# A change to a kernel

A Trainium2 kernel in Tile. Each change is traced through the code before it is run; then its result is given, and at the end why.

## The inputs

From the reference program:

~~~python
D_MODEL = 1024
BATCH = 1
SEQ = 512
DEPTH = 2
N_MEM = 256
HEAD_DIM = 64
N_MEM_HEADS = 4
MEM_WIDTH = N_MEM_HEADS * HEAD_DIM
CONV_WIDTH = D_MODEL - MEM_WIDTH
CONV_K = 3
N_Q_HEADS = CONV_WIDTH // HEAD_DIM
N_KV_HEADS = 4
GROUP = N_Q_HEADS // N_KV_HEADS
Q_WIDTH = N_Q_HEADS * HEAD_DIM
KV_WIDTH = N_KV_HEADS * HEAD_DIM
A_PROJ = 3 * CONV_WIDTH + MEM_WIDTH
B_PROJ = Q_WIDTH + MEM_WIDTH
WINDOW = 128
BLOCK = 128
REL_BUCKETS = 32
REL_MAX_DIST = 128
D_FF = ((8 * D_MODEL + 3 * 256 - 1) // (3 * 256)) * 256
N_A = DEPTH // 2
N_B = DEPTH - N_A
EPS = 1e-5
DEPTH_2 = 1
NSA_HEADS = 8
NSA_KV_GROUPS = 2
NSA_HEAD_DIM = 64
NSA_WIDTH = NSA_HEADS * NSA_HEAD_DIM
NSA_KV_WIDTH = NSA_KV_GROUPS * NSA_HEAD_DIM
CMP_LEN = 32
CMP_STRIDE = 16
CMP_HIDDEN = 256
SEL_BLOCK = 64
SEL_TOPN = 16
WINDOW_2 = 512
Q_BLOCK = 128
ROPE_THETA = 500000.0
ROPE_DIM = NSA_HEAD_DIM // 4
RET_HEADS = 4
RET_QK_DIM = 128
RET_V_DIM = 256
RET_QK_WIDTH = RET_HEADS * RET_QK_DIM
RET_CHUNK = 128
def setup_inputs(seed=0):
    out = dict(first_inputs(seed))
    for name, value in second_inputs(seed + 1).items():
        if name != "x":
            out[name + "_2"] = value
    return out
def setup_inputs(seed=0):
    import zlib
    import numpy as np
    out = dict(_drawn_inputs(seed))
    spreads = {}
    factors = {'kv_norm': 4.045,
     'b_sinks': 6.336,
     'mem_norm': 7.334,
     'b_nsa_gate_2': 8.0,
     'cmp_pe_k_2': 64.0,
     'cmp_pe_v_2': 8.0}
    for name, (base, spread) in spreads.items():
        noise = np.random.default_rng([zlib.crc32(name.encode()), seed]).standard_normal(out[name].shape)
        drawn = base * np.exp(spread * noise) if base else spread * noise
        out[name] = __import__('jax').numpy.asarray(drawn.astype(out[name].dtype))
    for name, factor in factors.items():
        out[name] = (out[name] * factor).astype(out[name].dtype)
    return out
~~~

## The kernel

This version passes the check below. Parts that the changes do not touch are left out, as marked.

~~~python
from contextlib import ExitStack
import numpy as np
import concourse.bass as bass
import concourse.tile as tile
from concourse import mybir
F32 = mybir.dt.float32
F32R = mybir.dt.float32r
I32 = mybir.dt.int32
AF = mybir.ActivationFunctionType
ALU = mybir.AluOpType
AX = mybir.AxisListType
PSUM = bass.MemoryType.PSUM
DRAM = bass.MemoryType.DRAM
S = 512
D = 1024
NC8 = 8
# ... lines 17 to 38 stand in the diff
    def slot(self, tag, dtype=F32, shape=(128, 512), name="s"):
        return self.sl.tile(list(shape), dtype, name=self.nm(name), tag=tag, bufs=self.bufs[tag])
    def small(self, n, dtype=F32, name="m"):
        return self.sm.tile([128, n], dtype, name=self.nm(name), tag=f"{name}{n}")
    def psum(self, tag, shape=(128, 512)):
        return self.psp.tile(list(shape), F32, name=self.nm(tag), tag=tag, bufs=self.pbufs[tag])
    def const(self, name, shape, dtype=F32):
        return self.cst.tile(list(shape), dtype, name=name)
    def copy(self, out, in_, scale=1.0):
        self.nc.scalar.activation(out, in_, AF.Copy, scale=scale)
    def mul(self, out, a, b, eng=None):
        (eng or self.nc.vector).tensor_tensor(out, a, b, op=ALU.mult)
    def stt(self, out, a, s, b, op0, op1, eng=None):
        (eng or self.nc.vector).scalar_tensor_tensor(out, a, s, b, op0=op0, op1=op1)
    def lo_of(self, out, x, hi, scale=None):
        if scale is None:
            self.nc.vector.tensor_tensor(out, x, hi.bitcast(F32), op=ALU.subtract)
        else:
            self.stt(out, x, scale, hi.bitcast(F32), ALU.mult, ALU.subtract)
    def split_one(self, x, tag, scale=None, n=256, name="s"):
        t = self.slot(tag, F32R, (128, KWORDS) if tag == "v" else (128, 512), name)
        hi, lo = t[:, :n], t[:, n:2 * n]
        self.copy(hi, x, 1.0 if scale is None else scale)
        self.lo_of(lo, x, hi, scale)
        return hi, lo
    def split(self, x, tag, scale=None, n=512, name="s"):
        hi = self.slot(tag, F32R, name=name + "h")
        lo = self.slot(tag, F32R, name=name + "l")
        self.copy(hi[:, :n], x, 1.0 if scale is None else scale)
        self.lo_of(lo[:, :n], x, hi[:, :n], scale)
        return hi, lo
    def weights(self, src, nk, nn, parts=1):
        nc, n = self.nc, nk * nn
        raw = self.wp.tile([128, 1120], F32, name=self.nm("wr"), tag="wr", bufs=self.wbufs["wr"])
        hi = self.wp.tile([128, WMAX], F32R, name=self.nm("wh"), tag="wh", bufs=self.wbufs["wh"])
        lo = self.wp.tile([128, WMAX], F32R, name=self.nm("wl"), tag="wl", bufs=self.wbufs["wl"])
        step = n // parts
        for s in (slice(a, a + step) for a in range(0, n, step)):
            nc.sync.dma_start(raw[:, s], src[:, s] if parts > 1 else src)
        for s in (slice(a, a + step) for a in range(0, n, step)):
            self.copy(hi[:, s], raw[:, s])
            self.lo_of(lo[:, s], raw[:, s], hi[:, s])
        v = lambda t: t[:, :n].rearrange("p (k c) -> p k c", k=nk)
        return v(hi), v(lo)
    def mm3(self, ps, ah, al, bh, bl, start, stop):
        mm = self.nc.tensor.matmul
        mm(ps, ah, bh, start=start, stop=False)
        mm(ps, ah, bl, start=False, stop=False)
        mm(ps, al, bh, start=False, stop=stop)
    def proj(self, ps, src, rhs, w=None, order=None):
        n = ps.shape[1]
        wh, wl = w or self.weights(src, len(rhs), 128)
# ... lines 91 to 94 left out
    def proj_tok(self, src, rhs, nn, ntb, done, nk=4, tag=("pp",)):
        units = [self.weights(src[:, j], nk, nn) for j in range(len(rhs) // nk)]
        mm = self.nc.tensor.matmul
        for tb in range(ntb):
            ps = self.psum(tag[tb % len(tag)])[:, :nn]
            for k, (ah, al) in enumerate(rhs):
                wh, wl = (u[:, k % nk] for u in units[k // nk])
# ... lines 102 to 106 left out
    def square_sum(self, chunks, n=512, first=False, gain2=None, tags=("sa", "s")):
# ... lines 108 to 110 left out
        last = len(chunks) - 1
# ... lines 112 to 125 left out
    def token_mean(self, acc, n, eps, div):
        nt = n // 128
        ps = self.psum("tp")[:, :2 * nt].rearrange("p (t c) -> p t c", c=2)
# ... lines 129 to 131 left out
        self.nc.vector.tensor_scalar(v, ps[:, :, 0], 1.0 / div, eps, op0=ALU.mult, op1=ALU.add)
        return v
    def rsqrt(self, v):
        nc, n = self.nc, v.shape[1]
        b = self.small(n, I32, "ri")
        nc.vector.tensor_scalar(b, v.bitcast(I32), 1, None, op0=ALU.logical_shift_right)
        nc.vector.tensor_scalar(b, b, -1, 0x5F3759DF, op0=ALU.mult, op1=ALU.add)
        y = b.bitcast(F32)
        for _ in range(3):
            t, z = self.small(n, name="rt"), self.small(n, name="rz")
# ... lines 142 to 144 left out
    def newton(self, z, t, y, v):
        self.stt(t, y, -0.5, y, ALU.mult, ALU.mult)
        self.mul(t, t, v)
        self.stt(z, t, 1.5, y, ALU.add, ALU.mult)
    def spread(self, rs, name):
        nc, nt = self.nc, rs.shape[1]
        dg = self.slot("s", name="dg")
        for t in range(nt):
            nc.vector.tensor_scalar(dg[:, t * 128:t * 128 + 128], self.ident, rs[:, t:t + 1], None, op0=ALU.mult)
        ps = self.psum("tp")
        n = nt * 128
        nc.tensor.matmul(ps[:, :n], self.ones, dg[:, :n], start=True, stop=True)
        r = self.const(name, [128, n]) if n < 512 else self.slot("R", name=name)
        self.copy(r, ps[:, :n])
        return r
    def gained(self, chunks, gain, tags=("h",) * 8):
        return [self.split(x, tags[c], gain[:, c:c + 1], name="g") for c, x in enumerate(chunks)]
    def stack_q(self, x):
        n = x.shape[1]
        e, o = (self.slot("q", F32R, name="q") for _ in range(2))
        lo = lambda out, a, b: self.nc.vector.tensor_tensor(out, a, b.bitcast(F32), op=ALU.subtract)
        self.copy(e[:64, :n], x[:64])
        self.copy(o[64:, :n], x[64:])
        lo(e[64:, :n], x[:64], e[:64, :n])
        lo(o[:64, :n], x[64:], o[64:, :n])
        return e[:, :n], o[:, :n]
    def stack_k(self, x, packed=False, tag="b"):
        n = x.shape[1]
        lo = lambda out, a, b: self.nc.vector.tensor_tensor(out, a, b.bitcast(F32), op=ALU.subtract)
        res = []
        for i in range(2):
            me, other = slice(64 * i, 64 * i + 64), slice(64 - 64 * i, 128 - 64 * i)
            h = self.slot(tag, F32R, name="kh")
            l = h[:, n:] if packed else self.slot(tag, F32R, name="kl")
            self.copy(h[me, :n], x[me])
            self.copy(h[other, :n], x[me])
            lo(l[me, :n], x[me], h[me, :n])
            lo(l[other, :n], x[me], h[me, :n])
            res.append((h[:, :n], l[:, :n]))
        return res
# ... lines 185 to 199 stand in the diff
            self.nc.tensor.transpose(ps[:, c:c + 128], src, self.ident)
        return ps
    def split_p(self, x):
        n = x.shape[1]
        if n <= 256:
# ... lines 205 to 235 stand in the diff
        nc.sync.dma_start(self.x[0], T["x"][:, 0])
        self.h0 = self.gained(self.x[:1], self.gain(0))
        self.w0 = [self.weights(T["a_w_in"][i], 8, 128, 2) for i in (0, 12)]
        for c in range(1, 8):
            nc.sync.dma_start(self.x[c], T["x"][:, c])
        self.conv = self.const("conv", [128, 18])
        nc.scalar.dma_start(self.conv, T["conv"])
        self.sink = self.const("sink", [128, 12])
        nc.scalar.dma_start(self.sink, T["b_sinks"].to_broadcast([128, 12]))
        self.negsink = self.const("negsink", [128, 12])
# ... lines 246 to 248 left out
    def bias_loads(self):
        rel, hot = self.small(12), self.slot("s")
# ... lines 251 to 253 left out
    def bias_tables(self, loaded):
        nc, T = self.nc, self.T
        rel, hot = loaded
        ps = self.psum("po")
        nc.tensor.matmul(ps[:12, :384], rel[:32], hot[:32, :384], start=True, stop=True)
        msk, row = self.slot("t"), self.slot("t")
        nc.gpsimd.dma_start(msk[:12, :384], T["bandmask"].to_broadcast([12, 384]))
        nc.vector.tensor_tensor(row[:12, :384], ps[:12, :384], msk[:12, :384], op=ALU.add)
# ... lines 262 to 264 left out
        nc.gpsimd.dma_start(d2, d1.rearrange("h x -> (h x)").unsqueeze(0).to_broadcast([128, 12 * 384]))
        self.band = d2
    def bias(self, pair):
        b = self.slot("s", name="bias").rearrange("p (h k) -> p h k", h=2)
        a = self.band[:, :]
        self.nc.gpsimd.dma_start(b, bass.AP(a.tensor, a.offset + 127 + 768 * pair, [[12 * 384 - 1, 128], [384, 2], [1, 256]]))
        return b
    def mem_rows(self, tag="pb"):
# ... lines 273 to 278 left out
        if self.mrs is None:
            acc = self.square_sum(chunks, 256, True, tags=("pa", "pa"))
            self.mrs = self.keep(self.rsqrt(self.token_mean(acc, 256, 1e-5, 1024.0)), "mrs")
            self.mR = self.spread(self.mrs, "mR")
        g = self.gain(5)
        return [self.split_one(x, tag, g[:, c:c + 1], name="gm") for c, x in enumerate(chunks)]
    def mem_kv(self, layer):
        nc, T = self.nc, self.T
        gm = self.mem_rows()
        ks = []
        for b in range(2):
            ps = self.psum("lg")[:, :256]
            self.proj(ps, T["w_mem_k"][layer, b], gm)
            kk = self.slot("t", name="mk")[:, :256]
            self.mul(kk, ps, self.mR)
# ... lines 294 to 317 stand in the diff
                for qp in range(2):
                    lg = self.psum("lg", (128, 2, 256))
                    for j in range(2):
                        qb = 2 * qp + j
                        self.logits(lg[:, j], qs[h][:, qb * 128:qb * 128 + 128], ks[h])
                    nm, den, r = (self.small(2, name=n) for n in ("nm", "den", "rec"))
                    nc.vector.tensor_reduce(nm, lg, op=ALU.max, axis=AX.X, negate=True)
                    p = self.slot("pa", name="p").rearrange("p (j k) -> p j k", j=2)
                    for j in range(2):
                        nc.scalar.activation(p[:, j], lg[:, j], AF.Exp, bias=nm[:, j:j + 1], accum_out=den[:, j:j + 1])
                    nc.vector.reciprocal(r, den)
                    for j in range(2):
                        self.scaled(p[:, j], r[:, j:j + 1])
# ... lines 331 to 341 stand in the diff
        self.proj(ps, src, h)
        q = self.slot("t", name="qs")
        self.stt(q, ps, 0.125, R, ALU.mult, ALU.mult)
        if rope:
            q = rope(q)
        return q
    def residual(self, src, ys, order=range(8)):
        for c in range(8):
            ps = self.psum("lg" if c & 2 else "pp")
            self.proj(ps, src[c], ys, order=order)
            self.nc.vector.tensor_tensor(self.x[c], self.x[c], ps, op=ALU.add)
    def norm_row(self, eps, name, first=False):
        acc = self.square_sum(self.x, first=first)
        rs = self.rsqrt(self.token_mean(acc, 512, eps, 1024.0))
        return rs, self.spread(rs, name)
    def keep(self, t, name):
        k = self.const(name, list(t.shape))
        self.nc.vector.tensor_copy(k, t)
        return k
    def conv_block(self, c, h, R, tag, w=(None, None), banks=("pp", "pp", "lg")):
        nc, w_in = self.nc, self.T["a_w_in"]
        tap = lambda i: self.conv[:, 3 * c + i:3 * c + i + 1]
        pu, pc, pb = (self.psum(b) for b in banks)
        self.proj(pu, w_in[c], h, w[0])
        u = self.slot("t", name="u")
        self.mul(u, pu, R)
        self.proj(pc, w_in[12 + c], h, w[1])
        v = self.slot("t", name="v")
        self.mul(v, pc, R)
        self.mul(v, v, u, nc.gpsimd)
        y = self.slot("t", name="y")
        nc.vector.tensor_scalar(y, v, tap(2), None, op0=ALU.mult)
        self.stt(y[:, 1:], v[:, :511], tap(1), y[:, 1:], ALU.mult, ALU.add)
        self.stt(y[:, 2:], v[:, :510], tap(0), y[:, 2:], ALU.mult, ALU.add)
        self.proj(pb, w_in[6 + c], h)
        b = self.slot("t", name="b")
        self.mul(b, pb, R)
        self.mul(y, y, b, nc.gpsimd)
        return self.split(y, tag, name="y")
    def layer_a(self):
        nc, T = self.nc, self.T
        h = self.h0 + self.gained(self.x[1:], self.gain(0)[:, 1:])
        _, R = self.norm_row(1e-5, "Ra", True)
        ys = [self.conv_block(0, h, R, "b", self.w0)]
        ys.append(self.conv_block(1, h, R, "b", banks=("lg", "lg", "po")))
        ks, vs = self.mem_kv(0)
# ... lines 388 to 390 left out
        ym = self.mem_attention(qs, ks, vs)
        for c in range(2, 6):
            ys.append(self.conv_block(c, h, R, "pb"))
        self.residual(T["a_w_out"], ys + ym)
    def ffn(self, layer, between=None):
        nc, T = self.nc, self.T
        h = self.gained(self.x, self.gain(2 + layer))
        R = None
        tags = ["b"] * 4 + ["pb"] * 4, ["b"] * 4 + ["pa"] * 3, ["v"] * 4 + ["q"] * 2 + ["pb"]
        for g, (f0, f1) in enumerate(FFG):
# ... lines 401 to 403 left out
            for f in range(f0, f1):
                pg = self.psum("pp")
                self.proj(pg, T["w_gate"][layer, f], h)
                if R is None:
                    _, R = self.norm_row(1e-5, f"Rf{layer}")
                z = self.slot("t", name="z")
                self.mul(z, pg, R)
                nc.scalar.activation(z, z, AF.Silu)
                pu = self.psum("lg")
                self.proj(pu, T["w_up"][layer, f], h)
                u = self.slot("t", name="u")
                self.mul(u, pu, R)
                self.mul(u, u, z, nc.gpsimd)
                tag = tags[g][f - f0]
                act.append(self.split_one(u, tag, n=512, name="act") if tag == "v" else self.split(u, tag, name="act"))
            for c in range(8):
                ps = self.psum("po" if c % 3 == 2 else "tp")
                self.proj(ps, T["w_down"][layer, c][:, f0 * 128:f1 * 128], act)
                nc.vector.tensor_tensor(self.x[c], self.x[c], ps, op=ALU.add)
    def layer_b(self):
        nc, T = self.nc, self.T
        hk = self.gained(self.x, self.gain(4), ["pa"] * 3 + ["pb"] * 5)
        rs, R = self.norm_row(1e-5, "Rb")
        rs = self.keep(rs, "rsb")
# ... lines 428 to 430 left out
            nc.gpsimd.dma_start(xd[c], self.x[c])
        ks = []
        for b in range(2):
            ps = self.psum("pp")
            self.proj(ps, T["w_kv_k"][b], hk)
            kk = self.slot("t", name="k")
            self.mul(kk, ps, R)
# ... lines 438 to 448 stand in the diff
        for b in range(2):
            qs += self.stack_q(self.queries(T["b_w_q"][6 + b], h, R))
        ym = self.mem_attention(qs, mk, mv)
        ys = []
# ... lines 453 to 468 stand in the diff
        p = []
        for qp in range(2):
            lg = self.psum("lg", (128, 2, 256))
            t = self.slot("pa", name="p").rearrange("p (j k) -> p j k", j=2)
            for j in range(2):
                qb = 2 * qp + j
                k0 = max(qb - 1, 0) * 128
                self.logits(lg[:, j], q[:, qb * 128:qb * 128 + 128], [a[:, k0:k0 + 256] for a in ks[kv]])
                n = 256 if qb else 128
                nc.vector.tensor_tensor_reduce(t[:, j, :n], lg[:, j, :n], bias[:, 256 - n:], -1.0, self.negsink[:, hd:hd + 1],
                                               ALU.add, ALU.min, nm[:, qb:qb + 1])
                nc.scalar.activation(t[:, j, :n], t[:, j, :n], AF.Exp, bias=nm[:, qb:qb + 1], scale=-1.0, accum_out=den[:, qb:qb + 1])
                p.append(t[:, j, :n])
        nc.scalar.activation(es, nm, AF.Exp, bias=self.sink[:, hd:hd + 1])
        nc.vector.tensor_tensor(es, es, den, op=ALU.add)
# ... lines 484 to 498 stand in the diff
        a, b = self.slot("s", name="ra"), self.slot("s", name="rb")
        self.mul(a, x, cos, nc.gpsimd)
        if shuffle:
            nc.vector.stream_shuffle(b, x, [i ^ 8 if i < 16 else i for i in range(32)])
            self.mul(b, b, sin)
        else:
            self.mul(b[:64], x[64:], sin[64:])
            self.mul(b[64:], x[:64], sin[:64])
        nc.vector.tensor_tensor(a, a, b, op=ALU.add)
# ... lines 508 to 512 left out
    def silu(self, ps, R, tag):
        z = self.halfsilu_pre(ps, R)
        t = self.slot(tag, name="sz")
        self.nc.scalar.activation(t, z, AF.Tanh)
        self.stt(t, t, 1.0, z, ALU.add, ALU.mult)
        return t
    def compress(self, kT, j):
        nc, T = self.nc, self.T
        pe = self.small(32)
        nc.gpsimd.dma_start(pe, T["cmp_pe"][j])
        fl = [self.slot("pb", name="flat")[:, :496].rearrange("p (l c) -> p l c", l=8) for _ in range(2)]
        for half in range(2):
            for par in range(2):
                for g in range(2):
                    src = kT[64 * g:64 * g + 64]
                    first = 16 * half + par
                    a = src[:, first:first + 1]
# ... lines 530 to 552 stand in the diff
        nc.scalar.activation(s, s, AF.Tanh, scale=0.7978845608028654)
        self.stt(s, s, 1.0, x, ALU.add, ALU.mult)
        tp = self.psum("tp")
        hid = self.slot("b", name="hid")[:, :128].rearrange("p (k g c) -> p k g c", k=2, g=2)
        nc.vector.memset(hid[:, :, :, 31:], 0.0)
        for k in range(2):
            nc.tensor.transpose(tp[:, k * 64:k * 64 + 62], s[:, k * 128:k * 128 + 128], self.ident[:62, :62])
        self.copy(hid[:, :, :, :31], tp[:, :128].rearrange("p (k g) -> p k g", k=2)[:, :, :62].rearrange("p k (g c) -> p k g c", g=2), 0.5)
# ... lines 561 to 563 left out
    def compressed_k(self, hw):
        nc = self.nc
        mm = nc.tensor.matmul
        hid, w2 = hw
        ps = self.psum("tp")[:, :64]
        for k in range(2):
            mm(ps, w2[:, k], hid[:, k].rearrange("p g c -> p (g c)"), start=k == 0, stop=k == 1)
        self.kc = []
        for g in range(2):
            t = self.const(f"kc{g}", [128, 64])
# ... lines 574 to 576 left out
            self.kc.append(t)
    def compressed_v(self, hw):
        nc = self.nc
        mm = nc.tensor.matmul
        hid, w2 = hw
        self.vc = []
        for g in range(2):
            rep = self.slot("b", name="rep")[:, :256].rearrange("p (k r c) -> p k r c", k=2, r=4)
            for k in range(2):
                nc.vector.tensor_copy(rep[:, k], hid[:, k, g].unsqueeze(1).to_broadcast([128, 4, 32]))
            ps = self.psum("tp")[:, :64]
# ... lines 588 to 599 stand in the diff
        nc = self.nc
        lg = self.psum("lg", (128, 4, 4, 32))
        for i in range(2):
            for qb in range(4):
                nc.tensor.matmul(lg[:, qb, 2 * i:2 * i + 2].rearrange("p h c -> p (h c)"), qpair[i][:, qb * 128:qb * 128 + 128],
                                 self.kc[g], start=True, stop=True)
        p = self.slot("pa", name="pc").rearrange("p (q h c) -> p q h c", q=4, h=4)
        nc.vector.tensor_tensor(p, lg, self.cmask.rearrange("p (q c) -> p q c", q=4).unsqueeze(2).to_broadcast([128, 4, 4, 32]), op=ALU.add)
        m, den = self.small(16), self.small(16)
        m3, den3 = (a.rearrange("p (q h) -> p q h", q=4) for a in (m, den))
        nc.vector.tensor_reduce(m3, p, op=ALU.max, axis=AX.X)
        nc.vector.tensor_scalar(m, m, -1.0e20, None, op0=ALU.max)
        nc.vector.tensor_tensor(p, p, m3.unsqueeze(3).to_broadcast([128, 4, 4, 32]), op=ALU.subtract)
        nc.scalar.activation(p, p, AF.Exp)
        nc.vector.tensor_reduce(den3, p, op=ALU.add, axis=AX.X)
        nc.vector.tensor_scalar(den, den, 1.1754943508222875e-38, None, op0=ALU.max)
        r = self.small(16)
        nc.vector.reciprocal(r, den)
        r3 = r.rearrange("p (q h) -> p q h", q=4)
# ... lines 619 to 654 stand in the diff
        return t
    def second(self):
        nc, T = self.nc, self.T
        gf, gp = self.gain(6), self.gain(7)
        gg = self.const("gg", [128, 8])
        self.mul(gg, gf, gp)
        g2 = self.const("g2", [128, 8])
        self.mul(g2, gf, gf)
# ... lines 663 to 666 left out
        t = self.small(4, name="m3")
        self.stt(t, m1, 1e-6, m2, ALU.mult, ALU.add)
        rs = self.keep(self.rsqrt(t), "rs12")
        R = self.spread(rs, "R2")
# ... lines 671 to 674 left out
        self.causal = self.const("causal", [128, 512])
        nc.gpsimd.dma_start(self.causal, T["causal"])
        self.cmask = self.const("cmask", [128, 128])
        nc.gpsimd.dma_start(self.cmask, T["cmask"])
        bg = self.const("bg", [128, 24])
        nc.gpsimd.dma_start(bg, T["b_nsa_gate"].to_broadcast([128, 24]))
        nrope = [self.table("nrope", i) for i in range(2)]
        rope_n = lambda x: self.rope(x, nrope, True)
        def feat(i):
            ps = self.psum("pp")
            self.proj(ps, T["w_in"][i], h)
            return ps
        def scaled(i, name="f"):
            ps = feat(i)
            t = self.slot("t", name=name)
            self.mul(t, ps, R)
            return t
        k_c = rope_n(scaled(0))
        v_c = self.slot("t", name="v_c")
        self.mul(v_c, feat(1), R)
# ... lines 695 to 705 stand in the diff
            nc.vector.tensor_scalar(gt, gt, 0.5, 0.5, op0=ALU.mult, op1=ALU.add)
        self.proj_tok(T["w_in_vg"], h, 280, 4, done, tag=("pp", "lg"))
        y_n = []
        self.mt = []
        for g in range(2):
            q_of = lambda i: rope_n(self.queries(T["w_in"][4 + 2 * g + i], h, R))
            qp = [q_of(0)]
# ... lines 713 to 715 left out
            qp.append(q_of(1))
            if g == 0:
                pv = self.compress(v_c, 1)
                self.gate_ahead(h, R)
                hk = self.compress_gelu(pk, 0)
                self.gate_ahead(h, R)
                self.compressed_k(hk)
                hv = self.compress_gelu(pv, 1)
                self.gate_ahead(h, R)
                self.compressed_v(hv)
            for i in range(2):
# ... lines 727 to 740 stand in the diff
        for hd in range(4):
            y_r += self.retention(hd, h, R, rs, feat, scaled, rrope)
        merged = []
        for c in range(8):
            ta, tb = (self.merge_gate(i, h, R) for i in (2 * c, 2 * c + 1))
            self.outer_x(c)
            pa = self.psum("lg")
            self.proj(pa, T["w_nsa_o"][c], y_n)
            self.stt(ta, ta, 1.0, pa, ALU.add, ALU.mult)
            pb = self.psum("lg")
            self.proj(pb, T["w_ret_o"][c], y_r)
            self.stt(tb, tb, 1.0, pb, ALU.add, ALU.mult)
            nc.vector.tensor_tensor(ta, ta, tb, op=ALU.add)
            merged.append(self.split(ta, "pa" if c > 4 else "pb", 0.5, name="mg"))
        self.finish(merged)
    def retention(self, hd, h, R, rs, feat, scaled, rrope):
        nc, T = self.nc, self.T
        mm = nc.tensor.matmul
        dec = self.table("decay", hd)
        q = self.split(self.rope(scaled(12 + 2 * hd), rrope, False), "q", name="rq")
        k = self.split(self.rope(scaled(13 + 2 * hd), rrope, False), "q", name="rk")
        v = []
        def done(tb, ps):
            v.append(self.split_one(ps, "b", rs[:, tb:tb + 1], 256, "rv"))
        self.proj_tok(T["w_in_vr"][hd], h, 256, 4, done)
        att = []
        for kb in range(4):
            i0 = min(kb, 2) * 128
            lg = self.psum("lg")
            w = 512 - i0
            self.mm3(lg[:, :w], k[0][:, kb * 128:kb * 128 + 128], k[1][:, kb * 128:kb * 128 + 128], q[0][:, i0:], q[1][:, i0:], True, True)
            n = 512 - kb * 128
            a = self.slot("t", name="att")
            self.mul(a[:, :n], lg[:, kb * 128 - i0:w], dec[:, :n])
            att.append(self.split(a[:, :n], "pb", n=n, name="at"))
        pos = [self.psum("po" if i else "tp", (128, 2, 256)) for i in range(2)]
        st, mv = self.small(24), self.small(8)
        for qb in range(4):
            po = pos[qb // 2][:, qb % 2]
            for kb in range(qb + 1):
                c = (qb - kb) * 128
                a, b = (x[:, c:c + 128] for x in att[kb])
                mm(po, a, v[kb][0][:, :256], start=kb == 0, stop=False)
                mm(po, a, v[kb][1][:, :256], start=False, stop=False)
                mm(po, b, v[kb][0][:, :256], start=False, stop=kb == qb)
            nc.vector.bn_stats(st[:, 6 * qb:6 * qb + 6], po)
            nc.vector.bn_aggr(mv[:, 2 * qb:2 * qb + 2], st[:, 6 * qb:6 * qb + 6])
        szs = [self.silu(feat(20 + 2 * hd + i), R, "t") for i in range(2)]
        var = self.small(4)
        nc.vector.tensor_scalar(var, mv.rearrange("p (q c) -> p q c", c=2)[:, :, 1], 1e-6, None, op0=ALU.add)
        ri = self.rsqrt(var)
        os_ = []
        for qb in range(4):
# ... lines 794 to 796 left out
        res = []
        for i in range(2):
            sz = szs[i]
            tp = self.transposes([(qb * 128, os_[qb][:, i * 128:i * 128 + 128]) for qb in range(4)], 512)
# ... lines 801 to 804 left out
        ps = self.psum("pp")
# ... lines 806 to 821 left out
    def outer_x(self, c):
# ... lines 823 to 827 left out
        nc.scalar.activation(t, t, AF.Copy, scale=self.gain(6)[:, c:c + 1])
        tp = self.transposes([(tb * 128, t[:, tb * 128:tb * 128 + 128]) for tb in range(4)], 512)
# ... lines 830 to 832 left out
    def finish(self, merged):
# ... lines 834 to 839 left out
        for tb in range(4):
# ... lines 841 to 844 left out
        ys = [[self.slot("b", name="yo") for _ in range(2)] for _ in range(4)]
# ... lines 846 to 852 left out
        for tb in range(4):
# ... lines 854 to 869 left out
        self.mrs = None
# ... lines 871 to 888 left out
def _constants():
# ... lines 890 to 916 left out
    lg = np.log(1.0 - 2.0 ** (-5.0 - np.arange(4)))
# ... lines 918 to 942 left out
    at, o = {}, 0
    for n, s in (("q_n", 512), ("k_c", 128), ("v_c", 128), ("k_s", 128), ("v_s", 128), ("k_w", 128), ("v_w", 128), ("g", 24),
                 ("z_n", 512), ("q_r", 512), ("k_r", 512), ("v_r", 1024), ("z_r", 1024), ("m_a", 1024), ("m_b", 1024)):
        at[n] = wi[:, o:o + s]
        o += s
    cols = [at["k_c"], at["v_c"], at["k_s"], at["k_w"], at["q_n"], at["z_n"]]
    for hd in range(4):
# ... lines 950 to 981 left out
~~~

## The check

Each version is built for the chip and then run in the instruction-level simulator with its race detector on. The run must end, and the outputs must be finite and agree with the reference within bounds. A version can fail by a data race, a semaphore race, a deadlock, NaN or inf, wrong values, a read of memory that it has not written, or a refusal by the build. The simulator fills memory that was never written with NaN and refuses most reads of bytes that still belong to an earlier tile. Tile gives a tile its slot at its first write; tiles of one tag take their slots in the order in which the code first writes them, while other ready work may be reordered; a deadlock over slots is found when the kernel is built. The race detector takes semaphore waits and drains, with what follows from them, as order. Queue order serves between TensorE's matmuls and transposes, except in the row-tile case below; on another engine it does not order a compute instruction's write after an earlier compute instruction's read, whatever the distance. It also counts as data races, when nothing orders them, two engines on one PSUM bank and 32-partition quadrant, reads included; two matmuls from different row tiles of one tiling mode into one bank and quadrant; and two Pool instructions in which different Q7 cores both read or both write the same 16 partitions, the cores being counted from each operand's start partition. A wait on an engine's compute instruction covers its earlier compute instructions. Most reads of SBUF or PSUM bytes last written under another tensor's name are refused, padding included.

## Change 1, to the kernel above

~~~diff
--- before.py
+++ after.py
@@ -17,22 +17,23 @@
 NMEM = 256
 NEG = -1.0e30
 WMAX = 1152
-KWORDS = 2 * 9 * 64
+KWORDS = 1024
 FFG = [(0, 8), (8, 15), (15, 22)]
 class Build:
     def __init__(self, ctx, tc, T, out):
         self.tc, self.nc, self.T, self.out = tc, tc.nc, T, out
         pool = lambda n, b, **k: ctx.enter_context(tc.tile_pool(name=n, bufs=b, **k))
-        self.cst = pool("cst", 1)
+        pool("pad", 1).tile([128, 160], F32, name="pad")
         self.wp = pool("wp", 1)
         self.wbufs = dict(wr=2, wh=3, wl=3)
         self.sl = pool("sl", 1)
+        self.cst = pool("cst", 1)
         self.sm = pool("sm", 4)
         self.psp = pool("psp", 1, space=PSUM)
         self.dr = pool("dr", 1, space=DRAM)
         self.n = 0
-        self.bufs = dict(h=16, b=16, t=4, pa=6, pb=10, q=4, v=4, x=8, R=1, s=3, sa=1, k3=2, v3=1)
-        self.pbufs = dict(pp=2, lg=3, tp=2, po=1)
+        self.bufs = dict(h=16, b=15, t=4, pa=6, pb=10, q=4, v=4, x=8, R=1, s=3, sa=1, s2=1)
+        self.pbufs = dict(pp=2, lg=2, tp=2, po=1)
     def nm(self, s):
         self.n += 1
         return f"{s}_{self.n}"
@@ -185,15 +186,12 @@
     def logits(self, ps, q, k):
         self.nc.tensor.matmul(ps, q, k[0], start=True, stop=False)
         self.nc.tensor.matmul(ps, q, k[1], start=False, stop=True)
-    def value_tile(self):
-        v = self.slot("v", F32R, (128, KWORDS), "v")
-        self.nc.gpsimd.memset(v.bitcast(F32), 0.0)
-        return v.rearrange("p (s j c) -> p s j c", s=2, c=64)
-    def fill_values(self, v, ps, rs):
-        hi, lo = v[:, 0, 1::2], v[:, 1, 1::2]
+    def fill_values(self, ps, rs, tag="v"):
+        v = self.slot(tag, F32R, (128, KWORDS) if tag == "v" else (128, 512), "v")[:, :512].rearrange("p (h s c) -> p h s c", h=4, s=2)
         src = ps.rearrange("p (h c) -> p h c", c=64)
-        self.copy(hi, src, rs)
-        self.lo_of(lo, src, hi, rs)
+        self.copy(v[:, :, 0], src, rs)
+        self.lo_of(v[:, :, 1], src, v[:, :, 0], rs)
+        return v.rearrange("p h s c -> p h (s c)")
     def transposes(self, parts, n):
         ps = self.psum("tp")
         for c, src in parts:
@@ -205,31 +203,23 @@
             return self.split_one(x, "pb", n=n, name="tp")
         h, l = self.split(x, "pb", n=n, name="tp")
         return h[:, :n], l[:, :n]
-    def pv(self, po, v, kv, odd, th, tl, start, stop):
-        s = slice(2 * kv, 2 * kv + 2) if odd else slice(2 * kv + 1, 2 * kv + 3)
-        vh, vl = (v[:, i, s].rearrange("p j c -> p (j c)") for i in range(2))
-        self.mm3(po, vh, vl, th, tl, start, stop)
-    def last_value(self, ps, rs):
-        v = self.slot("v3", F32, (128, 576), "v3").rearrange("p (j c) -> p j c", c=64)
-        self.nc.gpsimd.memset(v, 0.0)
-        self.copy(v[:, 1::2], ps.rearrange("p (h c) -> p h c", c=64), rs)
-        return v
-    def pv_last(self, po, v, kv, odd, ps, stop):
-        t = self.slot("k3", F32, (128, 128), "k3")
-        self.copy(t, ps)
-        s = slice(2 * kv, 2 * kv + 2) if odd else slice(2 * kv + 1, 2 * kv + 3)
-        self.nc.tensor.matmul(po, v[:, s].rearrange("p j c -> p (j c)"), t, start=False, stop=stop)
+    def pv(self, po, v, t, start, stop):
+        for i in range(2):
+            self.nc.tensor.matmul(po, v, t[i], start=start and i == 0, stop=stop and i == 1)
+    def heads_out(self, po, out):
+        t = self.slot("s2", shape=(128, 1024), name="half")[:64]
+        self.copy(t, po[64:])
+        for o in range(2):
+            sel = lambda a: a.rearrange("p (h n) -> p h n", h=2)[:, o]
+            self.nc.vector.tensor_tensor(out[64 * o:64 * o + 64], sel(po[:64]), sel(t), op=ALU.add)
     def scaled(self, p, r):
         self.nc.vector.tensor_scalar(p, p, r, None, op0=ALU.mult)
     def load_consts(self):
         nc, T = self.nc, self.T
         self.ident = self.const("ident", [128, 128])
         self.gains = self.const("gains", [128, 8 * 8])
-        self.const("pad", [128, 88])
         self.ones = self.const("ones", [128, 128])
         nc.vector.memset(self.ones, 1.0)
-        self.zero = self.const("zero", [128, 128], F32R)
-        self.copy(self.zero, self.ones, 0.0)
         nc.scalar.dma_start(self.gains, T["gains"])
         nc.scalar.dma_start(self.ident, T["ident"])
         self.x = [self.slot("x", name="x") for _ in range(8)]
@@ -294,24 +284,14 @@
             ks += self.stack_k(kk, True)
         vs = []
         def done(tb, ps):
-            hl = [self.slot("b", F32R, name="mv")[:, :384] for _ in range(2)]
-            for t in hl:
-                nc.gpsimd.memset(t.bitcast(F32), 0.0)
-            hi, lo = (t.rearrange("p (i c) -> p i c", i=2) for t in hl)
-            for i in range(2):
-                for o in range(2):
-                    src = ps[:, 128 * i + 64 * o:128 * i + 64 * o + 64]
-                    d = slice(128 * o, 128 * o + 64)
-                    self.copy(hi[:, i, d], src, self.mrs[:, tb:tb + 1])
-                    self.lo_of(lo[:, i, d], src, hi[:, i, d], self.mrs[:, tb:tb + 1])
-            vs.append(hl)
+            vs.append(self.fill_values(ps, self.mrs[:, tb:tb + 1], "b"))
         self.proj_tok(T["w_mem_v"][layer], gm, 256, 2, done, tag=("tp",) if layer else ("lg",))
         return ks, vs
     def mem_attention(self, qs, ks, vs):
         nc = self.nc
         res = []
         for pair in range(2):
-            po = self.psum("po")
+            po = self.psum("po", (128, 1024))
             for odd in range(2):
                 h = 2 * pair + odd
                 ps_ = []
@@ -331,11 +311,10 @@
                     ps_ += [p[:, 0], p[:, 1]]
                 for kb in range(2):
                     t = self.transposes([(qb * 128, ps_[qb][:, kb * 128:kb * 128 + 128]) for qb in range(4)], 512)
-                    th, tl = self.split_p(t)
-                    c = 192 * pair + 64 * odd
-                    vh, vl = (x[:, c:c + 128] for x in vs[kb])
-                    self.mm3(po, vh, vl, th, tl, odd == 0 and kb == 0, odd == 1 and kb == 1)
-            res.append(self.split(po, "b", name="ym"))
+                    self.pv(po[:, 512 * odd:512 * odd + 512], vs[kb][:, h], self.split_p(t), kb == 0, kb == 1)
+            y = self.slot("t", name="ym")
+            self.heads_out(po, y)
+            res.append(self.split(y, "b", name="ym"))
         return res
     def queries(self, src, h, R, rope=None):
         ps = self.psum("pp")
@@ -438,11 +417,7 @@
             ks += self.stack_k(kk, tag="x")
         vs = []
         def done(tb, ps):
-            v = self.value_tile()
-            self.fill_values(v, ps, rs[:, tb:tb + 1])
-            vs.append(v)
-            if tb == 3:
-                vs.append(self.last_value(ps, rs[:, 3:]))
+            vs.append(self.fill_values(ps, rs[:, tb:tb + 1]))
         self.proj_tok(T["w_kv_v"], hk, 256, 4, done, tag=("pp", "lg"))
         mk, mv = self.mem1
         qs = []
@@ -453,16 +428,15 @@
         for pair in range(6):
             q = self.stack_q(self.queries(T["b_w_q"][pair], h, R))
             bias = self.bias(pair)
-            po = self.psum("po")
-            nc.tensor.matmul(po.rearrange("p (a b) -> p a b", a=4), self.zero, self.zero.unsqueeze(1).to_broadcast([128, 4, 128]), start=True, stop=False)
-            for odd in range(2):
-                self.band_head(po, 2 * pair + odd, odd, q[odd], ks, vs, bias[:, odd])
-            ys.append(self.split(po, "b", name="y"))
+            probs = [self.band_probs(2 * pair + odd, q[odd], ks, bias[:, odd]) for odd in range(2)]
+            y = self.slot("t", name="yb")
+            self.heads_out(self.band_values(pair, probs, vs), y)
+            ys.append(self.split(y, "b", name="y"))
         self.x = [self.slot("x", name="x") for _ in range(8)]
         for c in range(8):
             nc.sync.dma_start(self.x[c], xd[c])
         self.residual(T["b_w_out"], ys + ym, [6, 7, 0, 1, 2, 3, 4, 5])
-    def band_head(self, po, hd, odd, q, ks, vs, bias):
+    def band_probs(self, hd, q, ks, bias):
         nc = self.nc
         kv = hd // 3
         nm, den, es, r = (self.small(4, name=n) for n in ("nm", "den", "es", "rec"))
@@ -484,15 +458,37 @@
         nc.vector.reciprocal(r, es)
         for qb in range(4):
             nc.vector.tensor_scalar(p[qb], p[qb], r[:, qb:qb + 1], None, op0=ALU.mult)
-        cur, prev = (lambda kb: p[kb][:, -128:]), (lambda kb: p[kb + 1][:, :128])
-        tp = self.transposes([(0, cur(0)), (128, prev(0)), (256, cur(1)), (384, prev(1))], 512)
-        th, tl = self.split_p(tp)
-        for kb in range(2):
-            self.pv(po[:, kb * 128:kb * 128 + 256], vs[kb], kv, odd, th[:, kb * 256:kb * 256 + 256], tl[:, kb * 256:kb * 256 + 256], False, False)
-        tp = self.transposes([(0, cur(2)), (128, prev(2)), (256, cur(3))], 384)
-        th, tl = self.split_p(tp[:, :256])
-        self.pv(po[:, 256:], vs[2], kv, odd, th, tl, False, False)
-        self.pv_last(po[:, 384:], vs[4], kv, odd, tp[:, 256:384], odd == 1)
+        return p
+    def band_values(self, pair, probs, vs):
+        kv = [(2 * pair + o) // 3 for o in range(2)]
+        cur, prev = (lambda p, kb: p[kb][:, -128:]), (lambda p, kb: p[kb + 1][:, :128])
+        po = self.psum("po", (128, 1024))
+        reg = lambda o, a, b: po[:, 512 * o + a:512 * o + b]
+        half = lambda t, i: [a[:, 256 * i:256 * i + 256] for a in t]
+        first = []
+        for o, p in enumerate(probs):
+            t = self.split_p(self.transposes([(0, cur(p, 0)), (128, prev(p, 0)), (256, cur(p, 1)), (384, prev(p, 1))], 512))
+            self.pv(reg(o, 0, 256), vs[0][:, kv[o]], half(t, 0), True, False)
+            first.append(t)
+        t = self.split_p(self.transposes([x for o, p in enumerate(probs) for x in ((256 * o, cur(p, 2)), (256 * o + 128, prev(p, 2)))], 512))
+        for o in range(2):
+            self.pv(reg(o, 256, 512), vs[2][:, kv[o]], half(t, o), True, False)
+            self.pv(reg(o, 128, 384), vs[1][:, kv[o]], half(first[o], 1), False, False)
+        tp = self.transposes([(128 * o, cur(p, 3)) for o, p in enumerate(probs)], 256)
+        if kv[0] == kv[1]:
+            th, tl = self.split_p(tp[:, :256])
+            last = po.rearrange("p (h n) -> p h n", h=2)[:, :, 384:]
+            self.pv(last, vs[3][:, kv[0]], [a.rearrange("p (h n) -> p h n", h=2) for a in (th, tl)], False, True)
+            return po
+        t = [self.slot("pb", F32R, name="tp").rearrange("p (h n) -> p h n", h=2) for _ in range(2)]
+        src = tp[:, :256].rearrange("p (h n) -> p h n", h=2)
+        for a in t:
+            self.nc.gpsimd.memset(a[:, :, :128].bitcast(F32), 0.0)
+        self.copy(t[0][:, :, 128:], src)
+        self.lo_of(t[1][:, :, 128:], src, t[0][:, :, 128:])
+        for o in range(2):
+            self.pv(reg(o, 256, 512), vs[3][:, kv[o]], [a[:, o] for a in t], False, True)
+        return po
     def rope(self, x, tables, shuffle):
         nc = self.nc
         cos, sin = tables
@@ -530,23 +526,30 @@
                     win = bass.AP(a.tensor, a.offset, [list(a.ap[0]), [2, 8], [16, 31]])
                     pp = pe[64 * g:64 * g + 64, first:16 * half + 16:2].unsqueeze(2).to_broadcast([64, 8, 31])
                     nc.vector.tensor_tensor(fl[half][64 * par:64 * par + 64, :, 31 * g:31 * g + 31], win, pp, op=ALU.add)
-        fs = [self.split(f.rearrange("p l c -> p (l c)"), "pb", n=496, name="fl") for f in fl]
-        ps = self.psum("pp")[:62, :256]
+        fs = []
+        for f in fl:
+            for i in range(2):
+                t = self.slot("pb", F32R, name="fl").rearrange("p (l c) -> p l c", l=4)
+                nc.gpsimd.memset(t.bitcast(F32), 0.0)
+                x = f[:, 4 * i:4 * i + 4]
+                self.copy(t[:, :, :62], x)
+                self.lo_of(t[:, :, 64:126], x, t[:, :, :62])
+                fs.append(t)
+        ps = self.psum("pp")[:, :256]
         mm = nc.tensor.matmul
         for u in range(4):
             wh, wl = self.weights(T["cmp_w1"][j, u], 4, 256)
             for k in range(4):
                 i = 4 * u + k
-                a, b = (f[:, 62 * (i % 8):62 * (i % 8) + 62] for f in fs[i // 8])
-                mm(ps, a, wh[:, k], start=i == 0, stop=False)
-                mm(ps, b, wh[:, k], start=False, stop=False)
-                mm(ps, a, wl[:, k], start=False, stop=i == 15)
+                mm(ps, fs[u][:, k], wh[:, k], start=i == 0, stop=False)
+                mm(ps, fs[u][:, k], wl[:, k], start=False, stop=i == 15)
         return ps
     def compress_gelu(self, ps, j):
         nc = self.nc
         x, s = self.slot("b", name="cx"), self.slot("b", name="cs")
         x, s = x[:62, :256], s[:62, :256]
-        nc.vector.tensor_copy(x, ps)
+        self.copy(s, ps[64:126])
+        nc.vector.tensor_tensor(x, ps[:62], s, op=ALU.add)
         self.mul(s, x, x)
         nc.vector.tensor_scalar(s, s, 0.044715, 1.0, op0=ALU.mult, op1=ALU.add)
         self.mul(s, s, x)
@@ -588,12 +591,12 @@
             for k in range(2):
                 mm(ps, rep[:, k].rearrange("p r c -> p (r c)"), w2[:, k, :64], start=k == 0, stop=k == 1)
             two = []
-            for i in range(2):
-                t = self.const(f"vc{g}{i}", [128, 128])
-                nc.vector.memset(t, 0.0)
-                for o in range(2):
-                    r = slice(64 * i + 32 * o, 64 * i + 32 * o + 32)
-                    nc.vector.tensor_copy(t[r, 64 * o:64 * o + 64], ps[r])
+            for hd in range(4):
+                t = self.const(f"vc{g}{hd}", [128, 128], F32R)
+                nc.vector.memset(t.bitcast(F32), 0.0)
+                r = slice(32 * hd, 32 * hd + 32)
+                self.copy(t[r, :64], ps[r])
+                self.lo_of(t[r, 64:], ps[r], t[r, :64])
                 two.append(t)
             self.vc.append(two)
     def cmp_probs(self, g, qpair):
@@ -619,36 +622,42 @@
         self.mul(r3, r3, self.gates.rearrange("p q (h b) -> p q h b", b=3)[:, :, 4 * g:4 * g + 4, 0])
         nc.vector.tensor_tensor(p, p, r3.unsqueeze(3).to_broadcast([128, 4, 4, 32]), op=ALU.mult)
         tp = self.transposes([(qb * 128, p[:, qb].rearrange("p h c -> p (h c)")) for qb in range(4)], 512)
-        t = self.slot("s", name="pct")
-        self.copy(t, tp)
-        return t
-    def causal_head(self, po, hd, odd, branch, q, start):
+        return self.split(tp, "pb", name="pct")
+    def causal_pair(self, po, pair, branch, q):
         nc = self.nc
-        g = hd // 4
+        g = pair // 2
         k = self.nk[branch][g]
-        den, nm, r = (self.small(4, name=n) for n in ("den", "nm", "rec"))
-        t = [self.slot("pa", name="p") for _ in range(3)]
-        p = [t[0][:, :128], t[1][:, :256], t[0][:, 128:], t[2]]
-        for qb in range(4):
-            n = 128 * (qb + 1)
-            w = max(n, 256)
-            lg = self.psum("lg")
-            self.logits(lg[:, :w], q[:, qb * 128:qb * 128 + 128], [a[:, :w] for a in k])
-            nc.vector.tensor_tensor_reduce(p[qb], lg[:, :n], self.causal[:, 512 - n:], -1.0, 1.0e30, ALU.add, ALU.min, nm[:, qb:qb + 1])
-            nc.scalar.activation(p[qb], p[qb], AF.Exp, bias=nm[:, qb:qb + 1], scale=-1.0, accum_out=den[:, qb:qb + 1])
-        nc.vector.reciprocal(r, den)
-        self.mul(r, r, self.gates[:, :, hd * 3 + 1 + branch])
-        for qb in range(4):
-            self.scaled(p[qb], r[:, qb:qb + 1])
-        for kb in range(3):
-            parts = [((qb - kb) * 128, p[qb][:, kb * 128:kb * 128 + 128]) for qb in range(kb, 4)]
-            if kb == 2:
-                parts.append((512 - kb * 128, p[3][:, 384:]))
-            tp = self.transposes(parts, 0)
-            th, tl = self.split_p(tp[:, :512 - kb * 128])
-            self.pv(po[:, kb * 128:], self.nv[kb], 2 * branch + g, odd, th, tl, start and kb == 0, False)
-            if kb == 2:
-                self.pv_last(po[:, 384:], self.nv[4], 2 * branch + g, odd, tp[:, 512 - kb * 128:640 - kb * 128], False)
+        mid = self.slot("pa", name="p")
+        probs = []
+        for odd in range(2):
+            hd = 2 * pair + odd
+            den, nm, r = (self.small(4, name=n) for n in ("den", "nm", "rec"))
+            t = [self.slot("pa", name="p") for _ in range(2)]
+            p = [t[0][:, :128], mid[:, 256 * odd:256 * odd + 256], t[0][:, 128:], t[1]]
+            for qb in range(4):
+                n = 128 * (qb + 1)
+                w = max(n, 256)
+                lg = self.psum("lg")
+                self.logits(lg[:, :w], q[odd][:, qb * 128:qb * 128 + 128], [a[:, :w] for a in k])
+                nc.vector.tensor_tensor_reduce(p[qb], lg[:, :n], self.causal[:, 512 - n:], -1.0, 1.0e30, ALU.add, ALU.min, nm[:, qb:qb + 1])
+                nc.scalar.activation(p[qb], p[qb], AF.Exp, bias=nm[:, qb:qb + 1], scale=-1.0, accum_out=den[:, qb:qb + 1])
+            nc.vector.reciprocal(r, den)
+            self.mul(r, r, self.gates[:, :, hd * 3 + 1 + branch])
+            for qb in range(4):
+                self.scaled(p[qb], r[:, qb:qb + 1])
+            probs.append(p)
+        view = po.rearrange("p (t h n) -> p t h n", t=2, h=2)
+        two = lambda a: a.rearrange("p (h n) -> p h n", h=2)
+        values = [self.nv[kb][:, 2 * branch + g] for kb in range(4)]
+        def block(kb, qbs):
+            n = 128 * len(qbs)
+            return [(n * o + 128 * j, p[qb][:, kb * 128:kb * 128 + 128]) for o, p in enumerate(probs) for j, qb in enumerate(qbs)]
+        for kb, qbs in ((0, (0, 1)), (0, (2, 3)), (1, (2, 3)), (2, (2, 3))):
+            t = self.split_p(self.transposes(block(kb, qbs), 512))
+            self.pv(view[:, qbs[0] // 2], values[kb], [two(a) for a in t], branch == 0 and kb == 0, False)
+        t = self.split_p(self.transposes(block(1, (1,)) + [(256 + c, x) for c, x in block(3, (3,))], 512))
+        for i, kb in enumerate((1, 3)):
+            self.pv(view[:, i, :, 128:], values[kb], [two(a[:, 256 * i:256 * i + 256]) for a in t], False, False)
     def table(self, name, i):
         t = self.slot("b", name=name)
         self.nc.gpsimd.dma_start(t, self.T[name][i])
@@ -695,11 +704,7 @@
         self.nk = [self.stack_k(rope_n(scaled(2 + i))) for i in range(2)]
         self.nv, self.gates = [], self.const("gates", [128, 4, 24])
         def done(tb, ps):
-            v = self.value_tile()
-            self.fill_values(v, ps[:, :256], rs[:, tb:tb + 1])
-            self.nv.append(v)
-            if tb == 3:
-                self.nv.append(self.last_value(ps[:, :256], rs[:, 3:]))
+            self.nv.append(self.fill_values(ps[:, :256], rs[:, tb:tb + 1]))
             gt = self.gates[:, tb]
             self.stt(gt, ps[:, 256:], rs[:, tb:tb + 1], bg, ALU.mult, ALU.add)
             nc.scalar.activation(gt, gt, AF.Tanh, scale=0.5)
@@ -727,14 +732,22 @@
                 pair = 2 * g + i
                 q = self.stack_q(qp[i])
                 sz = self.silu(feat(8 + pair), R, "b")
-                po = self.psum("po")
-                for odd in range(2):
-                    for br in range(2):
-                        self.causal_head(po, 2 * pair + odd, odd, br, q[odd], odd == 0 and br == 0)
+                po = self.psum("po", (128, 1024))
+                for br in range(2):
+                    self.causal_pair(po, pair, br, q)
                 if i == 0:
                     pct = self.cmp_probs(g, qp)
-                nc.tensor.matmul(po, self.vc[g][i], pct, start=False, stop=True)
-                self.mul(sz, po, sz)
+                view = po.rearrange("p (t h n) -> p t h n", t=2, h=2)
+                for half in range(2):
+                    for o in range(2):
+                        self.pv(view[:, half, o], self.vc[g][2 * i + o], [a[:, 256 * half:256 * half + 256] for a in pct], False, True)
+                y = self.slot("t", name="yo")
+                t = self.slot("s2", shape=(128, 1024), name="half")[:64]
+                self.copy(t, po[64:])
+                for o in range(2):
+                    nc.vector.tensor_tensor(y[64 * o:64 * o + 64].rearrange("p (t n) -> p t n", t=2), view[:64, :, o],
+                                            t.rearrange("p (t h n) -> p t h n", t=2, h=2)[:, :, o], op=ALU.add)
+                self.mul(sz, y, sz)
                 y_n.append(self.split(sz, "x", name="yn"))
         rrope = [self.table("rrope", i) for i in range(2)]
         y_r = []
~~~

### Trace

1. The diff in order.
 - Header: `KWORDS` 1152 to 1024; a `pad` pool; `cst` moved; `b` 16 to 15; `k3`, `v3` dropped; `s2=1` added; PSUM `lg` 3 to 2.
 - `value_tile`, `last_value`, `pv_last` removed; `fill_values` packs [hi|lo] per head; `pv` becomes two matmuls; `heads_out` adds the two partition halves.
 - `load_consts`: `pad` and `zero` removed.
 - `mem_kv`, `mem_attention`: values in `b`, `po` now (128, 1024), `ym` split into `b`.
 - `layer_b`: values in `v`; `band_head` becomes `band_probs` and `band_values`; `y` split into `b`.
 - `compress`: four `pb` tiles with hi at columns 0..61 and lo at 64..125 of each 128.
 - `compress_gelu`: adds `ps[64:126]` to `ps[:62]`.
 - `compressed_v`: eight `vc` constants. `cmp_probs` returns a split pair.
 - `causal_head` becomes `causal_pair`; `second` adds the halves with `s2`.

2. PSUM. Is there room? `pp` takes 2 banks, `lg` 2, `tp` 2, and `po` at 1024 fp32 is 4 KiB, 2 banks. The sum is 8, exactly full. Other `po` users (`bias_tables`, `conv_block`, `ffn`, `retention`) ask for 512 words and fit the larger slot. It closes.

3. SBUF per partition. Removed: `k3` 1024 bytes, `v3` 2304, one `b` 2048, `zero` 512, old `pad` 352, four `v` slots shrinking by 512 each 2048. That is 8288. Added: `s2` 4096, new `pad` 640, four more `vc` constants 2048. That is 6784. The change saves 1504 bytes, so space closes.

4. `fill_values` and `pv`. `v[:, :, 0]` and `v[:, :, 1]` are hi and lo, viewed as [128, 4, 128]. A stationary of 64 hi and 64 lo columns puts hi·t in partitions 0..63 and lo·t in 64..127; the moving parts are `t[0]` and `t[1]`. Summing the halves gives the full product. All 512 words read are written, under the same tile. The arithmetic closes.

5. `heads_out`: ScalarE copies `po[64:]` to partitions 0..63 of `s2`. Each VectorE add has one PSUM input, `sel(po[:64])`, and one SBUF input, `sel(t)`, so the one-PSUM-input rule in the Trainium skill's PSUM page is met. Output rows 64·o cover 0..127 over both trips. It closes.

6. `compress`: `memset` clears the whole `t`, then columns 0..61 and 64..125 are written, so 62, 63, 126, 127 are zero. `fs[u][:, k]` matches i = 4u + k, as `f[:, 4 * i:4 * i + 4]` supplies four chunks per tile. Rows 64..125 of `ps` hold the lo product; `compress_gelu` writes `s` from them before `x` reads it. It closes.

7. `causal_pair` flags. `view[:, 0]` is bank 0, both heads 256 columns; `view[:, 1]` is bank 1. With branch 0 and kb 0 each gets one start over all 512 columns, and later calls accumulate. The compressed branch has start False. Each head's last addition in a half carries a stop. `pa` holds mid plus two per head, 5 tiles, with `pa=6`. `cmp_probs` takes one later and its pair goes to `pb`. The slots close.

8. `pb` in `band_values`: `first` holds 2 × 2 tiles; the third split takes 2, the last at most 2. At most 8 of 10 are needed together. `pa` holds 2 tiles per head, 4 of 6. These close.

9. `b` in `layer_b`, now 15 slots. Does any point need 16 live? `split(self, x, tag, ...)` takes two tiles, `hi = self.slot(tag, ...)` and `lo = self.slot(tag, ...)`, each a full slot.
 - `mem_attention`: `res.append(self.split(y, "b", name="ym"))` for `pair in range(2)`: 4 tiles.
 - `for pair in range(6)`: `ys.append(self.split(y, "b", name="y"))`. After pair 0 the total is 6; after pair 2 it is 10; after pair 4 it is 14; pair 5 writes the 15th (hi) and the 16th (lo).
 - The only consumer is `self.residual(T["b_w_out"], ys + ym, [6, 7, 0, 1, 2, 3, 4, 5])`. There `self.proj(ps, src[c], ys, order=order)` runs for c = 0..7 over all eight pairs. Order 6, 7 comes first, but these `ym` tiles are read again at c = 1..7.

10. Can a slot be freed first? Every one of the 16 is read at c = 7, so none is released before the last projection. That projection, and already the one at c = 0, reads the lo tile of pair 5. That tile's first write, `self.lo_of(lo[:, :n], ...)`, waits for a `b` slot. Each of the 15 slots is held by an operand of the same residual. The earlier `b` tiles (`mk` and `mv`) being released does not help, since the 16 alone exceed 15. The old count was exactly 16 slots for 4 + 12 tiles, which agrees with the old constant. This is a cycle over slots on any schedule.

11. Remaining places: `band_values` flags. `reg(o, 0, 256)` starts in bank o; then `reg(o, 256, 512)` also has start True in that bank; then `reg(o, 128, 384)` accumulates. The Trainium skill's PSUM page says a first matmul clears the written bits of the whole 2 KiB bank on its quadrants. Columns 128..255 would therefore be overwritten by `vs[1]`, losing the `vs[0]` part for query block 1. That would be a fault, but only when run.

12. Also `last = po.rearrange("p (h n) -> p h n", h=2)[:, :, 384:]` with n = 512 names columns 384..511 of both banks. Pair 0 has kv 0 and 0, so one matmul targets two banks, against the skill's rule of one bank per matmul. The printed lines do not show whether the builder refuses this.

13. Ranking. The 16 live `b` tiles against 15 slots are certain and are found when the kernel is built, before any value is computed. The two-bank output could be refused even earlier, but that rests on an unseen check. The cleared bits come only at run time. The forecast is a deadlock over the `b` slots in `layer_b`.

Verdict before the run: it deadlocks (chance of passing: 4 in 100).

### Result

The version deadlocked.

~~~text
DeadlockException: Deadlock detected!
Tile wh_1197_5981 (needed by I-5984, InstActivation from kernel.py::49) is waiting for a slot of tag 'wh' of pool 'wp' (bufs=3); all of that tag's slots are held by wh_1185_5885, wh_1189_5917, wh_1193_5949.
Tile wr_1204_6044 (needed by I-6047, InstDMACopy from kernel.py::78) is waiting for a slot of tag 'wr' of pool 'wp' (bufs=2); all of that tag's slots are held by wr_1196_5980, wr_1200_6012.
Tile yl_1174_5864 (needed by I-5866, InstTensorTensor from kernel.py::56) is waiting for a slot of tag 'b' of pool 'sl' (bufs=15); all of that tag's slots are held by yh_1012_5218, yh_1052_5378, yh_1092_5538, yh_1133_5703, yh_1173_5863, yh_971_5053, yl_1013_5219, yl_1053_5379, yl_1093_5539, yl_1134_5704, yl_972_5054, ymh_894_4779, ymh_931_4893, yml_895_4780, yml_932_4894.
If the tiles on a line above must be live at the same time, raise bufs= for their tag or give some of them another tag.
  line 991, in kernel: with tile.TileContext(nc) as tc, ExitStack() as ctx:
~~~

## Why change 1 failed

Another version passed the same check. Against the failing version (the hunks that bear on the fault; 4 others are left out):

~~~diff
--- before.py
+++ after.py
@@ -32,7 +32,7 @@
         self.psp = pool("psp", 1, space=PSUM)
         self.dr = pool("dr", 1, space=DRAM)
         self.n = 0
-        self.bufs = dict(h=16, b=15, t=4, pa=6, pb=10, q=4, v=4, x=8, R=1, s=3, sa=1, s2=1)
+        self.bufs = dict(h=16, b=16, t=4, pa=6, pb=10, q=4, v=4, x=8, R=1, s=4, sa=1)
         self.pbufs = dict(pp=2, lg=2, tp=2, po=1)
     def nm(self, s):
         self.n += 1
@@ -472,14 +472,9 @@
             first.append(t)
         t = self.split_p(self.transposes([x for o, p in enumerate(probs) for x in ((256 * o, cur(p, 2)), (256 * o + 128, prev(p, 2)))], 512))
         for o in range(2):
-            self.pv(reg(o, 256, 512), vs[2][:, kv[o]], half(t, o), True, False)
+            self.pv(reg(o, 256, 512), vs[2][:, kv[o]], half(t, o), False, False)
             self.pv(reg(o, 128, 384), vs[1][:, kv[o]], half(first[o], 1), False, False)
         tp = self.transposes([(128 * o, cur(p, 3)) for o, p in enumerate(probs)], 256)
-        if kv[0] == kv[1]:
-            th, tl = self.split_p(tp[:, :256])
-            last = po.rearrange("p (h n) -> p h n", h=2)[:, :, 384:]
-            self.pv(last, vs[3][:, kv[0]], [a.rearrange("p (h n) -> p h n", h=2) for a in (th, tl)], False, True)
-            return po
         t = [self.slot("pb", F32R, name="tp").rearrange("p (h n) -> p h n", h=2) for _ in range(2)]
         src = tp[:, :256].rearrange("p (h n) -> p h n", h=2)
         for a in t:
~~~

The decisive rule comes from the message: all slots of a tag held by tiles that must live together with one more tile of that tag, which waits for a slot, is a deadlock. The header sets `b=15`. `split` takes two full tiles, `hi` and `lo`. `mem_attention` leaves 2 pairs in `b`, 4 tiles (`ymh`, `yml`). The loop `for pair in range(6)` with `ys.append(self.split(y, "b", name="y"))` adds 12, so 16 in all.

The only consumer is `self.residual(T["b_w_out"], ys + ym, ...)`, which reads all eight pairs for each of its eight `c`. No slot can be returned before the last `yl` is written. The message shows exactly this: 6 `yh`, 5 `yl`, 2 `ymh` and 2 `yml` hold 15 slots, and `yl_1174_5864` waits. The lines on `wh` and `wr` are likely consequences: weights of the stalled residual projections hold those slots.

The same appends with two tiles each stood in the passing kernel under `b=16`, which protected them. The repair's `b=16` cures the fault. In the same line `s2` goes (4096 bytes) and `s` rises to 4, so one more `s` slot and one more `b` slot of 2048 bytes each use exactly the room freed.

On a chip. The build stops while the instructions are being ordered, so no program exists and nothing reaches a chip.

The trace in hindsight. Steps 9 and 10 decided it, by the real cause: 4 + 12 tiles against 15 slots, with the message naming the same 15 holders. The sums recount: 8 PSUM banks, 8288 bytes removed, 6784 added.

Step 11's second fault, the second start in one bank in `band_values`, was not run. The passing version does not have it: `vs[2]` now takes `False, False`. Step 12's output across two banks was not run either, and the passing version drops that branch. Whether the builder refuses it stays open; step 12 left that to an unseen check. The result settles only the slot count.

To carry over. When a change lowers a tag's `bufs`, count every tile of that tag that one later consumer reads in full, hi and lo separately, and compare the total with the new count.
